# A change to a kernel

A Trainium2 kernel in Tile for eight cores. Each change is traced through the code before it is run; then its result is given, and at the end why.

## The inputs

From the reference program:

~~~python
D_MODEL = 1024
BATCH = 1
SEQ = 512
DEPTH = 1
HEAD_DIM = 64
RMS_EPS = 1e-6
DSWA_PATTERNS = ((128, 1), (512, 4), (2048, 16))
DSWA_HEADS_PER_GROUP = 4
DSWA_HEADS = len(DSWA_PATTERNS) * DSWA_HEADS_PER_GROUP
DSWA_BLOCK = 128
A_WIDTH = DSWA_HEADS * HEAD_DIM
GLA_HEADS = 4
GLA_DK = D_MODEL // 2 // GLA_HEADS
GLA_DV = D_MODEL // GLA_HEADS
GLA_GATE_RANK = 16
GLA_TAU = 16.0
GLA_CHUNK = 64
DSA_HEADS = 12
IDX_HEADS = 8
IDX_DIM = 64
IDX_TOPK = 256
DSA_QBLOCK = 128
REL_BUCKETS = 32
REL_MAX_DIST = 2048
N_BIAS_HEADS = DSWA_HEADS + DSA_HEADS
D_FF = -(-8 * D_MODEL // (3 * 256)) * 256
PLE_DIM = 256
_IN_WIDTHS = (
    A_WIDTH, A_WIDTH, A_WIDTH,
    GLA_HEADS * GLA_DK, GLA_HEADS * GLA_DK,
    GLA_HEADS * GLA_DV, GLA_HEADS * GLA_DV, GLA_GATE_RANK,
    DSA_HEADS * HEAD_DIM, HEAD_DIM, HEAD_DIM,
    IDX_HEADS * IDX_DIM, IDX_DIM, IDX_HEADS,
)
N_IN = sum(_IN_WIDTHS)
kernel_name = "hybrid_dswa_gla_dsa_gated_block"
_drawn_inputs = setup_float32
def setup_float32(seed: int = 0) -> dict:
    key = jax.random.key(0)
    ks = iter(jax.random.split(key, 32))
    def nrm(shape, scale):
        return jax.random.normal(next(ks), shape, jnp.float32) * scale
    def gain(shape):
        return 1.0 + nrm(shape, 0.05)
    D = D_MODEL
    return {
        "x": nrm((BATCH, SEQ, D), 1.0),
        "p": nrm((DEPTH, BATCH, SEQ, PLE_DIM), 1.0),
        "rel_bias": nrm((REL_BUCKETS, N_BIAS_HEADS), 0.2),
        "norm_mix": gain((DEPTH, D)),
        "w_in": nrm((DEPTH, D, N_IN), D ** -0.5),
        "qn_a": gain((DEPTH, HEAD_DIM)),
        "kn_a": gain((DEPTH, HEAD_DIM)),
        "qn_c": gain((DEPTH, HEAD_DIM)),
        "kn_c": gain((DEPTH, HEAD_DIM)),
        "w_alpha2": nrm((DEPTH, GLA_GATE_RANK, GLA_HEADS * GLA_DK), GLA_GATE_RANK ** -0.5),
        "b_alpha": nrm((DEPTH, GLA_HEADS * GLA_DK), 0.1),
        "gla_norm": gain((DEPTH, GLA_DV)),
        "w_out_a": nrm((DEPTH, DSWA_HEADS_PER_GROUP * HEAD_DIM, D), (DSWA_HEADS_PER_GROUP * HEAD_DIM) ** -0.5),
        "w_out_b": nrm((DEPTH, GLA_HEADS * GLA_DV, D), (GLA_HEADS * GLA_DV) ** -0.5),
        "w_out_c": nrm((DEPTH, DSA_HEADS * HEAD_DIM, D), (DSA_HEADS * HEAD_DIM) ** -0.5),
        "w_gate": nrm((DEPTH, D, 3 * D), D ** -0.5),
        "b_gate": nrm((DEPTH, 3 * D), 0.1),
        "w_o": nrm((DEPTH, D, D), D ** -0.5),
        "norm_ffn": gain((DEPTH, D)),
        "w_ffn_gate": nrm((DEPTH, D, D_FF), D ** -0.5),
        "w_ffn_up": nrm((DEPTH, D, D_FF), D ** -0.5),
        "w_ffn_down": nrm((DEPTH, D_FF, D), D_FF ** -0.5),
        "norm_ple": gain((DEPTH, D)),
        "w_ple_gate": nrm((DEPTH, D, D), D ** -0.5),
        "w_ple_proj": nrm((DEPTH, PLE_DIM, D), PLE_DIM ** -0.5),
    }
def setup_float32(seed=0):
    import zlib
    import numpy as np
    out = dict(_drawn_inputs(seed))
    spreads = {}
    factors = {'qn_a': 8.0,
     'kn_a': 8.0,
     'qn_c': 8.0,
     'kn_c': 8.0,
     'b_alpha': 3.862,
     'gla_norm': 3.583,
     'b_gate': 4.271,
     'norm_ple': 22.812,
     'rel_bias': 4.822}
    for name, (base, spread) in spreads.items():
        noise = np.random.default_rng([zlib.crc32(name.encode()), seed]).standard_normal(out[name].shape)
        drawn = base * np.exp(spread * noise) if base else spread * noise
        out[name] = __import__('jax').numpy.asarray(drawn.astype(out[name].dtype))
    for name, factor in factors.items():
        out[name] = (out[name] * factor).astype(out[name].dtype)
    return out
def setup_inputs():
    return {k: jnp.asarray(v).astype(jnp.bfloat16) for k, v in setup_float32(0).items()}
~~~

## The kernel

This version passes the check below. Parts that the changes do not touch are left out, as marked.

~~~python
import math
import ml_dtypes
import numpy as np
import concourse.bass as bass
from concourse import mybir
BF = mybir.dt.bfloat16
F32 = mybir.dt.float32
AF = mybir.ActivationFunctionType
ALU = mybir.AluOpType
AX = mybir.AxisListType
NEG = -1e30
GROUPS = [list(range(8))]
EPS = 1e-6
# ... lines 14 to 24 left out
TW = 2112
# ... lines 26 to 41 left out
def kernel(tc, ins, outs):
    nc = tc.nc
    out = outs[0]
    V, S, P, T, Y = nc.vector, nc.scalar, nc.gpsimd, nc.tensor, nc.sync
# ... lines 46 to 63 left out
    with contextlib.ExitStack() as es:
        W = es.enter_context(tc.tile_pool(name="w", bufs=1))
        R8 = es.enter_context(tc.tile_pool(name="r8", bufs=8))
        R = es.enter_context(tc.tile_pool(name="r", bufs=2))
        PS = es.enter_context(tc.tile_pool(name="ps", bufs=6, space=bass.MemoryType.PSUM))
        PT = es.enter_context(tc.tile_pool(name="pt", bufs=2, space=bass.MemoryType.PSUM))
# ... lines 70 to 78 left out
        def at(shape, name, dt=BF):
            if name in B1:
                return R8.tile(shape, dt, name=name, tag="b1")
            if name in B2:
                return R.tile(shape, dt, name=name, tag="rst")
            return W.tile(shape, dt, name=name, tag=TAGS.get(name, name))
        def ps(name="ps"):
            return PS.tile([128, 512], F32, name=name, tag="ps")
        def pst(name="pst"):
            return PT.tile([128, 1024], BF, name=name, tag="pt")
        def psq_(name):
            return PT.tile([128, 512], F32, name=name, tag="pt")
        dma_log = []
        hold = []
        def wdma(out, in_):
            d = Y.dma_start(out=out, in_=in_)
            for e in hold:
                tc.add_manual_dep(d.ins, e.ins.name, mybir.DependencyInfo(mybir.DependencyClass.Sync, mybir.DependencyReason.DATA), reason="behind the exchange")
            size = 1
            for n in out.shape:
                size *= n
            dma_log.append((d, size))
            ahead = 0
            for e, sz in reversed(dma_log[:-1]):
                ahead += sz
                if ahead >= 4 * 65536 * 2:
                    tc.add_manual_dep(d.ins, e.ins.name, mybir.DependencyInfo(mybir.DependencyClass.Sync, mybir.DependencyReason.DATA), reason="bounded queue")
                    break
        xo = wt([64, 1024], "xo")
        Y.dma_start(out=xo[:], in_=x_d[bass.ds(pid * 64, 64), :])
        cst = wt([128, 384], "cst")
        S.dma_start(out=cst[:], in_=c_cst[:, :])
        idb, jb, gm = cst[:, 0:128], cst[:, 128:256], cst[:, 256:384]
        gcol = wt([128, 3, 8], "gcol")
        S.dma_start(out=gcol[:, 0, :], in_=bass.AP(ins["norm_mix"], 0, [[1, 128], [128, 8]]))
        wc = wt([128, 8, 1480], "wc")
        wc_src = w_in[:, 5392:6872].rearrange("(k p) n -> p k n", p=128)
        for c0, c1 in ((1408, 1480), (896, 1408), (768, 896)):
            Y.dma_start(out=wc[:, :, c0:c1], in_=wc_src[:, :, c0:c1])
        wal = wt([128, 8, 16], "wal")
        Y.dma_start(out=wal[:], in_=w_in[:, 5376:5392].rearrange("(k p) n -> p k n", p=128))
        cm = wt([128, 256], "cm")
        for hf in range(2):
            Y.dma_start(out=cm[64 * hf:64 * hf + 64, :], in_=bass.AP(c_cm, 448 - 64 * pid + 256 * hf, [[1, 64], [1, 256]]))
        oh = wt([33, TW], "oh")
        Y.dma_start(out=oh[:, TC0:TC1], in_=c_g0[:, bass.ds(2 - 2 * pp, 1022)])
        Y.dma_start(out=oh[:, TC1:TCC], in_=c_g12[:, :])
        Y.dma_start(out=oh[:, TCC:TW], in_=c_cc[:, bass.ds(448 - 64 * pid, 578)])
        rb = wt([33, 16], "rb")
        V.memset(rb[:], 0.0)
        colb = wt([128, 16], "colb")
        V.memset(colb[:], 0.0)
        V.memset(rb[32:33, :], 1.0)
        Y.dma_start(out=rb[0:32, 0:3], in_=ins["rel_bias"][:, 0:12].rearrange("b (g h) -> b g h", h=4)[:, :, bass.ds(hh, 1)].rearrange("b g o -> b (g o)"))
        Y.dma_start(out=rb[0:32, 3:15], in_=ins["rel_bias"][:, 12:24])
        wa2 = wt([16, 128], "wa2")
        Y.dma_start(out=wa2[:], in_=ins["w_alpha2"][0][:, bass.ds(hh * 128, 128)])
        wab = wt([128, 8704], "wab")
        wb = wab[:, 0:4096].rearrange("p (j k n) -> p j k n", j=4, k=8)
# ... lines 138 to 145 stand in the diff
                wdma(tile_[:, k:k + step], v[:, k:k + step])
        ones = wt([128, 128], "ones")
        P.memset(ones[:], 1.0)
        onesf = wt([64, 128], "onesf", F32)
        P.memset(onesf[:], 1.0)
        mhalf = wt([128, 1], "mhalf", F32)
        P.memset(mhalf[:], -0.5)
# ... lines 153 to 155 left out
        iif = wt([128, 64], "iif", F32)
        P.tensor_copy(iif[0:64, :], idb[0:64, 0:64])
        P.tensor_copy(iif[64:128, :], idb[64:128, 64:128])
# ... lines 159 to 161 left out
        P.tensor_scalar(out=id2[:], in0=idb[:], scalar1=2.0, scalar2=None, op0=ALU.mult)
        iib = wt([128, 2, 128], "iib")
        P.memset(iib[:], 0.0)
        jj = wt([64, 128], "jj", F32)
        def rsqrt(out_ap, in_ap, n, scale, parts, eng=None):
            tmp = R.tile([128, 16], F32, name="rsm", tag="rsm")
            if eng is None:
                S.activation(tmp[0:parts, 0:n], in_ap, AF.Copy, scale=scale)
                P.tensor_scalar(out=tmp[0:parts, 0:n], in0=tmp[0:parts, 0:n], scalar1=EPS, scalar2=None, op0=ALU.add)
                P.tensor_tensor(out=out_ap, in0=tmp[0:parts, 0:n], in1=mhalf[0:parts, :].to_broadcast([parts, n]), op=ALU.pow)
            else:
                eng.tensor_scalar(out=tmp[0:parts, 0:n], in0=in_ap, scalar1=scale, scalar2=EPS, op0=ALU.mult, op1=ALU.add)
                P.tensor_tensor(out=out_ap, in0=tmp[0:parts, 0:n], in1=mhalf[0:parts, :].to_broadcast([parts, n]), op=ALU.pow)
        def row_bcast(rs, n, name, eng=None):
            dg = R.tile([64, 4, 64], F32, name="dg_" + name, tag="dg")
            (eng or P).tensor_tensor(out=dg[:, 0:n, :], in0=iif[0:64, :].unsqueeze(1).to_broadcast([64, n, 64]), in1=rs.unsqueeze(2).to_broadcast([64, n, 64]), op=ALU.mult)
            pb = ps("pbc_" + name)
            T.matmul(pb[:, 0:64 * n], onesf[:], dg[:, 0:n, :], start=True, stop=True)
            return pb
# ... lines 181 to 191 left out
        for h in range(2):
            sl = slice(4 * h, 4 * h + 4)
# ... lines 194 to 197 left out
        for h in range(2):
            sl = slice(4 * h, 4 * h + 4)
# ... lines 200 to 209 left out
        def proj_own(dst, col0, m, rev=True):
# ... lines 211 to 222 left out
        V.tensor_tensor(out=ikf[:], in0=pki[:, 0:64], in1=rsbI[:], op=ALU.mult)
        mI = at([128, 2, 64], "mI")
        V.tensor_copy(mI[:, 0, :], ikf[:])
        V.tensor_tensor(out=mI[:, 1, :], in0=ikf[:], in1=mI[:, 0, :], op=ALU.subtract)
        xgn = xgf[:, :, ::-1]
        uo1 = at([128, 8, 64], "uo1")
        V.tensor_tensor(out=uo1[:], in0=xgn, in1=rsbI[:].unsqueeze(1).to_broadcast([128, 8, 64]), op=ALU.mult)
        rs2 = at([64, 1], "rs2", F32)
        V.scalar_tensor_tensor(out=rs2[:], in0=rso[:], scalar=1.0 / 64, in1=rso[:], op0=ALU.mult, op1=ALU.mult)
# ... lines 232 to 235 left out
        for k in range(8):
            for s in range(2):
                for e in range(2):
                    T.matmul(pw[64 * e:64 * e + 64, 0:8], uo[:, k, s, :], wc[:, k, 1472:1480], start=(k == 0 and s == 0), stop=(k == 7 and s == 1))
# ... lines 240 to 246 left out
        uG = at([128, 8, 8, 64], "uG")
        alT = at([16, 8, 64], "alT")
        iqn = at([128, 2, 256], "iqn")
        S.copy(iqn[:, 0, :], pq[:, 0:256])
        V.tensor_tensor(out=iqn[:, 1, :], in0=pq[:, 0:256], in1=iqn[:, 0, :], op=ALU.subtract)
# ... lines 252 to 256 left out
        iws = at([128, 4], "iws", F32)
        for e in range(2):
            V.tensor_copy(iws[64 * e:64 * e + 64, :], pw[64 * e:64 * e + 64, 0:8].rearrange("p (t e) -> p t e", e=2)[:, :, e])
        rsr = at([128, 2], "rsr", F32)
        V.tensor_copy(rsr[:, 0:1], prr[:, 0:1])
        V.scalar_tensor_tensor(out=rsr[:, 1:2], in0=rsr[:, 0:1], scalar=1.0 / 64, in1=rsr[:, 0:1], op0=ALU.mult, op1=ALU.mult)
        uTR = at([128, 8, 768], "uTR")
        uT = uTR[:, :, 0:512]
        uR = uTR[:, :, 512:768].rearrange("p k (f t) -> p k f t", f=2)
        colf = wt([128, 16], "colf", F32)
        nba = at([128, 1], "nba", F32)
        with tc.collective(replica_groups=GROUPS, shared_outs=[ika[:], uG[:], alT[:]], sems=3) as cc:
            sems = cc.sems
            incs = [cc.remote_dma_broadcast_einops(ika[:].rearrange("p r s c -> p r (s c)"), mI[:].rearrange("p s c -> p (s c)"), remote_sem=sems[0], repeat="R p f -> S p R f"),
                    cc.remote_dma_broadcast_einops(uG[:].rearrange("p r k c -> p r (k c)"), uo1[:].rearrange("p k c -> p (k c)"), remote_sem=sems[1], repeat="R p f -> S p R f")]
            col(ins["qn_c"], 0, 0, 0, two, 128)
            incs.append(cc.remote_dma_broadcast_einops(alT[:], alo[:], remote_sem=sems[2], repeat="R p f -> S p R f"))
# ... lines 274 to 289 stand in the diff
        pk = ps("pk")
        proj_hi(pk[0:64, 0:64], 768, 64, rev=False)
        proj_hi(pk[0:64, 64:128], 832, 64, rev=False)
        tabs = at([16, TW], "tabs")
        def table(j, pb):
# ... lines 295 to 309 stand in the diff
        sqk = at([64, 64], "sqk")
# ... lines 311 to 328 stand in the diff
        def top(r0, r1, *between):
            between = list(between)
            for r in range(r0, r1):
                V.max(vals[:, 8 * r + 1:8 * r + 9], cur[0])
                if between:
                    between.pop(0)()
                if r < 15:
                    nxt = work[:, r % 2, :]
                    V.match_replace(out=nxt, in_to_replace=vals[:, 8 * r + 1:8 * r + 9], in_values=cur[0], imm_value=-3e38)
                    cur[0] = nxt
                if between:
# ... lines 340 to 362 stand in the diff
        wa_src = w_in[:, 0:2304].rearrange("(k p) (t s) -> p k t s", p=128, s=256)
        def load_wa(d, t):
            wdma(wa[:, :, d, :], wa_src[:, :, t, bass.ds(hh * 64, 64)])
# ... lines 366 to 383 stand in the diff
            for g in range(2):
                Y.dma_start(out=biasA[:, r, 512 + 128 * g:640 + 128 * g], in_=tab_ap((1 + g) * TW + TC1 + 256 * g, [[1, 128], [1, 128]]))
        wg = wt([128, 8, 384], "wg")
        wg_src = ins["w_gate"][0][:, bass.ds(pid * 384, 384)].rearrange("(k p) n -> p k n", p=128)
        for k in range(0, 8, 2):
            wdma(wg[:, k:k + 2], wg_src[:, k:k + 2])
# ... lines 390 to 417 stand in the diff
        en = bpack[:, 4, :]
        S.activation(en, bcum, AF.Exp, scale=1.0 / 16)
        S.activation(ep, bcum, AF.Exp, scale=-1.0 / 16)
        top(7, 8)
        kin = at([128, 512], "kin")
        qin = at([128, 512], "qin")
# ... lines 424 to 448 stand in the diff
                sl = slice(64 * e, 64 * e + 64)
                T.matmul(psq[sl, t:t + 1], sqq[sl, t * 64:(t + 1) * 64], ones[sl, 0:1], start=True, stop=True)
# ... lines 451 to 480 stand in the diff
        stb = at([128, 7, 128], "stb")
        def st_step(n):
            a, b = n // 2, n % 2
            if n == 0:
# ... lines 485 to 509 stand in the diff
        rG = at([128, 8, 3, 64], "rG")
# ... lines 511 to 518 stand in the diff
        def add_C(t):
            P.tensor_tensor(out=LC[:, t, :], in0=LC[:, t, :], in1=biasC[:, t, :], op=ALU.add)
        def logits_C(t):
            pl = psq_("plC")
            T.matmul(pl[:], qT2[:, t, :, :], kT, start=True, stop=True)
            S.activation(LC[:, t, :], pl[:], AF.Copy, scale=rsq[:, t:t + 1])
# ... lines 525 to 564 stand in the diff
        woc = wt([128, 6, 1024], "woc")
        wload(woc, ins["w_out_c"][0], 6, 2)
        woa = wt([128, 2, 1024], "woa")
        wload(woa, ins["w_out_a"][0], 2, 2)
        po = wt([64, 256], "po")
        Y.dma_start(out=po[:], in_=ins["p"][0][0][bass.ds(pid * 64, 64), :])
        oC = at([128, 6, 64], "oC")
        nmC = at([128, 6], "nmC", F32)
# ... lines 573 to 579 stand in the diff
            if t % 3 == 0:
                poCs[t // 3] = ps("poC")
            poC = poCs[t // 3]
            pt = pst("pt_pC")
            for j in range(4):
                T.transpose(pt[:, j * 128:(j + 1) * 128], pCs[t][:, j * 128:(j + 1) * 128], idb[:])
            pTC = R.tile([128, 512], BF, name="pTC", tag="pTC")
            cp(pTC[:], pt[:, 0:512])
            return lambda: [T.matmul(poC[:, (t % 3) * 64:(t % 3) * 64 + 64], pTC[:, j * 128:(j + 1) * 128], vC[:, j, :], start=(j == 0), stop=(j == 3)) for j in range(4)]
        oCrs = {}
        def c_fin(g):
            gs = slice(3 * g, 3 * g + 3)
# ... lines 592 to 594 left out
            V.tensor_tensor(out=oCrs[g][:], in0=poCs[g][:, 0:192].rearrange("p (t d) -> p t d", t=3), in1=lr[:].unsqueeze(2).to_broadcast([128, 3, 64]), op=ALU.mult)
        def c_tr(g):
            gs = slice(3 * g, 3 * g + 3)
            pt = pst("pt_oC")
            for t in range(3):
                T.transpose(pt[0:64, t * 128:(t + 1) * 128], oCrs[g][:, t, :], idb[:])
            ptv = pt[0:64, 0:384].rearrange("p (t e q) -> p t e q", t=3, e=2)
            V.tensor_copy(oC[0:64, gs, :], ptv[:, :, 0, ::-1])
            S.copy(oC[64:128, gs, :], ptv[:, :, 1, ::-1])
        mG = at([128, 8, 3, 64], "mG")
        pgts = {}
        def gate_mm(j, k0, k1):
            if j not in pgts:
                pgts[j] = ps("pgate")
            for k in range(k0, k1):
                T.matmul(pgts[j][:], wg[:, k, 128 * j:128 * j + 128], uG[:, :, k, :], start=(k == 0), stop=(k == 7))
        def gate_fin(j):
            S.activation(mG[:, :, j, :], pgts[j][:].rearrange("p (s c) -> p s c", s=8), AF.Tanh, bias=colf[:, 7 + j:8 + j], scale=0.5)
# ... lines 613 to 616 left out
        def a_soft(r):
            pg0 = pg0s[r]
            L = R.tile([128, 768], F32, name="LA", tag="LA")
            nm = R.tile([128, 2], F32, name="nmA", tag="nmA")
            V.tensor_tensor_reduce(out=L[:, 0:512], in0=pg0[:], in1=biasA[:, r, 0:512], scale=-1.0, scalar=3e38, op0=ALU.add, op1=ALU.min, accum_out=nm[:, 0:1])
            V.tensor_tensor_reduce(out=L[:, 512:768], in0=pg12[:, r * 256:(r + 1) * 256], in1=biasA[:, r, 512:768], scale=-1.0, scalar=nm[:, 0:1], op0=ALU.add, op1=ALU.min, accum_out=nm[:, 1:2])
            pAx = at([128, 768], "pAx%d" % r)
            S.activation(pAx[:], L[:], AF.Exp, bias=nm[:, 1:2], scale=-1.0, accum_out=lA[:, r:r + 1])
            pAs.append(pAx)
        def a_out(r, cp):
            pt = pst("pt_pA")
            for j in range(6):
                T.transpose(pt[:, j * 128:(j + 1) * 128], pAs[r][:, j * 128:(j + 1) * 128], idb[:])
            pTA = R.tile([128, 768], BF, name="pTA", tag="pTA")
            cp(pTA[:], pt[:, 0:768])
            vi = [0, 1, 2, 3, 4 + 2 * r, 5 + 2 * r]
            return lambda: [T.matmul(poA[:, r * 64:r * 64 + 64], pTA[:, j * 128:(j + 1) * 128], vA[:, vi[j], :], start=(j == 0), stop=(j == 5)) for j in range(6)]
# ... lines 634 to 639 left out
                    T.matmul(pys[j][:, f * 64:(f + 1) * 64], w_[:, k, f * 128:(f + 1) * 128], o_[:, k, :], start=(k == 0), stop=(k == kn - 1))
        def y_gate(j):
            g = at([128, 8, 64], "yg%d" % j)
            for h in range(2):
# ... lines 644 to 653 stand in the diff
            for i, n, m_ in ((1, 2, jb), (2, 3, idb), (3, 4, idb)):
                T.transpose(ptq[64:128, 256 * i + r * 128:256 * i + 128 + r * 128], nA[:, 5 * r + n, :], m_[:])
# ... lines 656 to 664 stand in the diff
        V.tensor_scalar(out=qkB[:], in0=ptk[0:64, 0:512], scalar1=colf[0:64, 3:4], scalar2=None, op0=ALU.mult)
        poT = ps("poT")
        for a in range(4):
            T.matmul(poT[:, a * 128:(a + 1) * 128], vB[:, a, :], attT[:, a, :], start=True, stop=False)
            for b in range(2):
# ... lines 670 to 678 stand in the diff
            T.matmul(pg0s[r][:], qkA[0:64, r * 128:(r + 1) * 128], qkB[:], start=True, stop=True)
        a_log(0)
        pg12 = ps("pg12")
        for r in range(2):
            rs_ = slice(r * 128, r * 128 + 128)
# ... lines 684 to 739 stand in the diff
        gate_fin(2)
        incG = cc.remote_dma_broadcast_einops(rG[:].rearrange("p s j c -> p s (j c)"), mG[:].rearrange("p s j c -> p s (j c)"), remote_sem=semG, rearrange="R p S f -> S p R f")
        o5()
        c_tr(0)
# ... lines 744 to 746 left out
        V.tensor_reduce(out=ssB[:], in_=rBv[0:64, :, :, 64:66], axis=AX.XY, op=ALU.add)
# ... lines 748 to 750 left out
        dgB = R.tile([64, 4, 64], F32, name="dg_B", tag="dg")
        V.tensor_tensor(out=dgB[:], in0=iif[0:64, :].unsqueeze(1).to_broadcast([64, 4, 64]), in1=rsB[:].unsqueeze(2).to_broadcast([64, 4, 64]), op=ALU.mult)
        c_tr(1)
        pbB = ps("pbc_B")
        T.matmul(pbB[:, 0:256], onesf[:], dgB[:], start=True, stop=True)
# ... lines 756 to 769 left out
        wdma(wfd[0:96, 2, :], ins["w_ffn_down"][0][bass.ds(pid * 352 + 256, 96), :])
# ... lines 771 to 779 left out
        V.tensor_tensor(out=GAB[:], in0=yga[:], in1=ygb[:], op=ALU.add)
        GT = at([128, 8, 64], "GT")
        ygc = at([128, 8, 64], "yg2")
        for h in range(2):
            pyc = ps("pyc")
            sl = slice(4 * h, 4 * h + 4)
# ... lines 786 to 793 left out
        for k0 in (0, 4):
# ... lines 795 to 798 left out
        def row_stats(sq, nm_, scale, fill=None):
# ... lines 800 to 808 left out
            pb = ps("pbc_" + nm_)
# ... lines 810 to 820 left out
        with tc.collective(replica_groups=GROUPS, shared_outs=[fT[0], fT[1], rsbA[:]], sems=3) as cc:
            sems = cc.sems
            incs = []
            for h in range(2):
                sl = slice(4 * h, 4 * h + 4)
# ... lines 826 to 828 left out
                incs.append(cc.remote_dma_broadcast_einops(fT[h].rearrange("p s k c -> p s (k c)"), fo[:, sl].rearrange("p k c -> p (k c)"), remote_sem=sems[h], repeat="R p f -> S p R f"))
# ... lines 830 to 832 left out
            pb = row_stats(sqf, "f", 0.5, lambda: warm(5))
            rsm = at([128, 64], "rsmf", F32)
            V.tensor_copy(rsm[:], pb[:, 0:64])
            incs.append(cc.remote_dma_broadcast_einops(rsbA[:], rsm[:], remote_sem=sems[2], repeat="R p f -> S p R f"))
# ... lines 837 to 878 left out
        with tc.collective(replica_groups=GROUPS, shared_outs=[mrD[:, 1, 512 * a:512 * b] for a, b in pieces], sems=3) as cc:
            sems = cc.sems
            incs = []
            for i, (a, b) in enumerate(pieces):
# ... lines 883 to 892 left out
                incs.append(cc.remote_dma_broadcast_einops(rDs[i].rearrange(flat), mDs[i].rearrange(flat), remote_sem=sems[i], rearrange="R p S f -> S p R f"))
            pt = pst("pt_p")
# ... lines 895 to 944 left out
        with tc.collective(replica_groups=GROUPS, shared_outs=[oAll[:, 1024 * a:1024 * b] for a, b in outs_], sems=3) as cc:
            sems = cc.sems
            incs = []
            for i, (a, b) in enumerate(outs_):
# ... lines 949 to 953 left out
                pt = pst("pt_o")
# ... lines 955 to 957 left out
                incs.append(cc.remote_dma_broadcast_einops(oAs[i], oR[:, 128 * a:128 * b], remote_sem=sems[i], repeat="R p f -> S p R f"))
# ... lines 959 to 962 left out
~~~

## The check

Each version is built for the chip and then run in the instruction-level simulator with its race detector on. The run must end, and the outputs must be finite and agree with the reference within bounds. A version can fail by a data race, a semaphore race, a deadlock, NaN or inf, wrong values, a read of memory that it has not written, or a refusal by the build. The simulator fills memory that was never written with NaN and refuses most reads of bytes that still belong to an earlier tile. Tile gives a tile its slot at its first write; tiles of one tag take their slots in the order in which the code first writes them, while other ready work may be reordered; a deadlock over slots is found when the kernel is built. The race detector takes semaphore waits and drains, with what follows from them, as order. Queue order serves between TensorE's matmuls and transposes, except in the row-tile case below; on another engine it does not order a compute instruction's write after an earlier compute instruction's read, whatever the distance. It also counts as data races, when nothing orders them, two engines on one PSUM bank and 32-partition quadrant, reads included; two matmuls from different row tiles of one tiling mode into one bank and quadrant; and two Pool instructions in which different Q7 cores both read or both write the same 16 partitions, the cores being counted from each operand's start partition. A wait on an engine's compute instruction covers its earlier compute instructions. Most reads of SBUF or PSUM bytes last written under another tensor's name are refused, padding included.

## Change 1, to the kernel above

~~~diff
--- before.py
+++ after.py
@@ -138,8 +138,6 @@
         wa = wab[:, 4096:8704].rearrange("p (k t s) -> p k t s", k=8, t=9)
         for j, off in enumerate([hh * 128 + 2304, hh * 128 + 2816, hh * 256 + pp * 128 + 3328, hh * 256 + pp * 128 + 4352]):
             wdma(wb[:, j], w_in[:, bass.ds(off, 128)].rearrange("(k p) n -> p k n", p=128))
-        for k in range(0, 8, 4):
-            wdma(wc[:, k:k + 4, 0:768], wc_src[:, k:k + 4, 0:768])
         def wload(tile_, src, kk_, step):
             v = src.rearrange("(k p) n -> p k n", p=128)
             for k in range(0, kk_, step):
@@ -274,16 +272,19 @@
             for i, t_ in enumerate([ika, uG, alT]):
                 cc.wait_inc(sems[i], incs[i], acquire=[t_[:]])
         acc = at([128, 2, 512], "acc", F32)
+        iifw = at([128, 4, 64], "iifw", F32)
+        V.tensor_tensor(out=iifw[:], in0=iif[:].unsqueeze(1).to_broadcast([128, 4, 64]), in1=iws[:].unsqueeze(2).to_broadcast([128, 4, 64]), op=ALU.mult)
+        rls = []
         for t in range(4):
             pi = ps("pidx")
             for s in range(2):
                 T.matmul(pi[:], iqs[:, t, :, :], ika[:, :, s, :], start=(s == 0), stop=(s == 1))
-            rl = R.tile([128, 512], F32, name="rl", tag="LA")
-            S.activation(rl[:], pi[:], AF.Relu)
-            if t == 0:
-                V.tensor_scalar(out=acc[:, 0, :], in0=rl[:], scalar1=iws[:, 0:1], scalar2=None, op0=ALU.mult)
+            rl = acc[:, t, :] if t < 2 else R.tile([128, 512], F32, name="rl", tag="LA")[:]
+            if t % 2 == 0:
+                S.activation(rl, pi[:], AF.Relu)
             else:
-                V.scalar_tensor_tensor(out=acc[:, t % 2, :], in0=rl[:], scalar=iws[:, t:t + 1], in1=acc[:, (t + 1) % 2, :], op0=ALU.mult, op1=ALU.add)
+                V.tensor_scalar(out=rl, in0=pi[:], scalar1=0.0, scalar2=None, op0=ALU.max)
+            rls.append(rl)
         def proj_hi(dst, col0, m, rev=True):
             for k in range(8):
                 T.matmul(dst, wc[:, k, col0:col0 + m], uo[:, k, 0, :] if rev else uo[:, k, 0, ::-1], start=(k == 0), stop=(k == 7))
@@ -295,15 +296,10 @@
             n = min(512, TW - 512 * j)
             T.matmul(pb[0:16, 0:n], rb[:], oh[:, 512 * j:512 * j + n], start=True, stop=True)
             S.copy(tabs[:, 512 * j:512 * j + n], pb[0:16, 0:n])
-        for j in range(3):
-            table(j, ps("pb"))
         pss_ = ps("pscore")
-        pbq = ps("pbq")
-        def proj_q(k0, k1):
-            for k in range(k0, k1):
-                T.matmul(pbq[:], wb[:, 0, k, :], uG[:, :, k, :], start=(k == 0), stop=(k == 7))
-        for hf in range(2):
-            T.matmul(pss_[64 * hf:64 * hf + 64, 0:256], iif[:], acc[:, 1, 256 * hf:256 * hf + 256], start=True, stop=True)
+        for t in range(4):
+            for hf in range(2):
+                T.matmul(pss_[64 * hf:64 * hf + 64, 0:256], iifw[:, t, :], rls[t][:, 256 * hf:256 * hf + 256], start=(t == 0), stop=(t == 3))
         score = at([128, 256], "score", F32)
         V.tensor_tensor(out=score[:], in0=pss_[:, 0:256], in1=cm[:], op=ALU.add)
         mk = at([64, 128], "mk")
@@ -311,18 +307,25 @@
         S.activation(sqk[:], pk[0:64, 0:64], AF.Square)
         pssk = psq_("pssk")
         T.matmul(pssk[0:64, 0:1], sqk[:], ones[0:64, 0:1], start=True, stop=True)
+        pbq = ps("pbq")
+        def proj_q(k0, k1):
+            for k in range(k0, k1):
+                T.matmul(pbq[:], wb[:, 0, k, :], uG[:, :, k, :], start=(k == 0), stop=(k == 7))
         def copy_uT(k):
             P.tensor_copy(uT[:, k:k + 2, :].rearrange("p k (r c) -> p k r c", r=8), uG[:, :, k:k + 2, :].rearrange("p r k c -> p k r c"))
-        rsk = at([64, 1], "rsk", F32)
-        copy_uT(0)
         P.tensor_copy(colf[:, 6:7], colb[:, 6:7])
         P.tensor_scalar(out=nba[:], in0=colb[:, 6:7], scalar1=-1.0, scalar2=None, op0=ALU.mult)
         P.tensor_copy(colf[:, 1:2], colb[:, 1:2])
+        P.tensor_scalar(out=colf[:, 0:1], in0=colb[:, 0:1], scalar1=0.125, scalar2=None, op0=ALU.mult)
+        rsk = at([64, 1], "rsk", F32)
+        copy_uT(0)
         rsqrt(rsk[:], pssk[0:64, 0:1], 1, rs2[:, 0:1], 64)
         P.tensor_tensor(out=rsk[:], in0=rsk[:], in1=rso[:], op=ALU.mult)
         dgk = R.tile([64, 4, 64], F32, name="dg_k", tag="dg")
         P.tensor_tensor(out=dgk[:, 0:1, :], in0=iif[0:64, :].unsqueeze(1).to_broadcast([64, 1, 64]), in1=rsk[:].unsqueeze(2).to_broadcast([64, 1, 64]), op=ALU.mult)
         copy_uT(2)
+        kg = at([64, 64], "kg", F32)
+        S.activation(kg[:], pk[0:64, 0:64], AF.Copy, scale=colf[0:64, 1:2])
         vals = at([128, 129], "vals", F32)
         work = at([128, 2, 256], "work", F32)
         cur = [score[:]]
@@ -340,23 +343,19 @@
                     between.pop(0)()
         top(0, 1, lambda: V.memset(vals[:, 0:1], 3e38), lambda: V.tensor_tensor(out=mk[:, 64:128], in0=pk[0:64, 64:128], in1=rsbI[0:64, :], op=ALU.mult))
         proj_q(0, 4)
-        kg = at([64, 64], "kg", F32)
-        S.activation(kg[:], pk[0:64, 0:64], AF.Copy, scale=colf[0:64, 1:2])
         pz = ps("pz")
         T.matmul(pz[:], wa2[:], alT[:].rearrange("p r c -> p (r c)"), start=True, stop=True)
-        zab = bpack_ab = None
         bpack = at([128, 5, 512], "bpack", F32)
         zab = bpack[:, 0, :]
+        zmn = bpack[:, 1, :]
         S.activation(zab, pz[:], AF.Abs, bias=colf[:, 6:7])
         S.activation(zab, zab, AF.Exp, scale=-1.0)
-        zmn = bpack[:, 1, :]
         S.activation(zmn, pz[:], AF.Relu, bias=nba[:, 0:1], scale=-1.0)
         proj_q(4, 8)
-        for j in range(3, 5):
-            table(j, psq_("pb"))
         S.activation(zab, zab, AF.Ln, bias=1.0)
+        pbk_ = psq_("pbc_k")
+        T.matmul(pbk_[:, 0:64], onesf[:], dgk[:, 0:1, :], start=True, stop=True)
         tabd = DR.tile([16, TW], BF, name="tabd")
-        Y.dma_start(out=tabd[:], in_=tabs[:])
         td = tabd[:]
         def tab_ap(off, dims):
             return bass.AP(td.tensor, off + td.offset, dims)
@@ -366,18 +365,30 @@
         def ycol(src, off, dst_p, c, dims, n):
             Y.dma_start(out=colb[dst_p:dst_p + n, c:c + 1], in_=bass.AP(src, off, dims + [[1, 1]]))
         wa_order = list(enumerate([0, 1, 2, 5, 4, 7, 8, 3, 6]))
-        for d, t in wa_order[:4]:
+        for d, t in wa_order[:7]:
+            load_wa(d, t)
+        for k in range(0, 8, 4):
+            wdma(wc[:, k:k + 4, 0:768], wc_src[:, k:k + 4, 0:768])
+        for d, t in wa_order[7:]:
             load_wa(d, t)
         ycol(ins["qn_a"], 0, 0, 2, two, 128)
         ycol(ins["kn_a"], 0, 0, 3, two, 128)
         ycol(ins["gla_norm"], pp * 128, 0, 5, [[1, 128]], 128)
-        for d, t in wa_order[4:7]:
-            load_wa(d, t)
+        def proj_all(dst, lhs):
+            for k in range(8):
+                T.matmul(dst, lhs(k), uG[:, :, k, :], start=(k == 0), stop=(k == 7))
+        pbk = ps("pbk")
+        proj_all(pbk[:], lambda k: wb[:, 1, k, :])
+        for j in range(2):
+            table(j, psq_("pb"))
+        pr = ps("pbr")
+        proj_all(pr[:], lambda k: wb[:, 3, k, :])
+        for j in range(2, 5):
+            table(j, psq_("pb"))
+        Y.dma_start(out=tabd[:], in_=tabs[:])
         biasC = at([128, 6, 512], "biasC")
         for e in range(2):
             Y.dma_start(out=biasC[64 * e:64 * e + 64], in_=tab_ap((3 + e) * TW + TCC, [[1, 64], [2 * TW, 6], [1, 512]]))
-        for d, t in wa_order[7:]:
-            load_wa(d, t)
         biasA = at([128, 2, 768], "biasA")
         for r in range(2):
             Y.dma_start(out=biasA[:, r, 0:512], in_=tab_ap(TC0 + 1 - r, [[4, 128], [1, 512]]))
@@ -390,28 +401,18 @@
         Y.dma_start(out=colb[:, 7:10], in_=bass.AP(ins["b_gate"], pid * 384, [[1, 128], [128, 3]]))
         Y.dma_start(out=gcol[:, 1, :], in_=bass.AP(ins["norm_ffn"], 0, [[1, 128], [128, 8]]))
         Y.dma_start(out=gcol[:, 2, :], in_=bass.AP(ins["norm_ple"], 0, [[1, 128], [128, 8]]))
-        def proj_all(dst, lhs):
-            for k in range(8):
-                T.matmul(dst, lhs(k), uG[:, :, k, :], start=(k == 0), stop=(k == 7))
-        pbk_ = psq_("pbc_k")
-        T.matmul(pbk_[:, 0:64], onesf[:], dgk[:, 0:1, :], start=True, stop=True)
-        pbk = ps("pbk")
-        proj_all(pbk[:], lambda k: wb[:, 1, k, :])
-        pr = ps("pbr")
-        proj_all(pr[:], lambda k: wb[:, 3, k, :])
-        top(1, 4)
+        top(1, 5)
         V.tensor_tensor(out=mk[:, 0:64], in0=pbk_[0:64, 0:64], in1=kg[:], op=ALU.mult)
         kva = at([64, 8, 128], "kva")
         copy_uT(4)
+        copy_uT(6)
         cmk = tc.collective(replica_groups=GROUPS, shared_outs=[kva[:]], sems=1)
         cck = cmk.__enter__()
         (semk,) = cck.sems
         inck = cck.remote_dma_broadcast_einops(kva[:], mk[:], remote_sem=semk, repeat="R p f -> S p R f")
         P.tensor_tensor(out=zmn, in0=zmn, in1=zab, op=ALU.add)
-        copy_uT(6)
-        P.tensor_scalar(out=colf[:, 0:1], in0=colb[:, 0:1], scalar1=0.125, scalar2=None, op0=ALU.mult)
         P.tensor_copy(uR, uT.rearrange("p k (t f) -> p k f t", f=4)[:, :, bass.ds(gpp * 2, 2), :])
-        top(4, 7)
+        top(5, 7)
         bcum = bpack[:, 2, :]
         V.tensor_tensor_scan(out=bcum, data0=scm[:], data1=zmn, initial=0.0, op0=ALU.mult, op1=ALU.add)
         ep = bpack[:, 3, :]
@@ -424,25 +425,81 @@
         V.tensor_tensor(out=kin[:], in0=pbk[:], in1=en, op=ALU.mult)
         top(8, 9)
         V.scalar_tensor_tensor(out=qin[:], in0=pbq[:], scalar=128 ** -0.5, in1=ep, op0=ALU.mult, op1=ALU.mult)
-        top(9, 12)
+        top(9, 13)
         vB = at([128, 4, 128], "vB")
         pv = ps("pbv")
         for a in range(4):
             for k in range(8):
                 T.matmul(pv[:, a * 128:(a + 1) * 128], uT[:, k, a * 128:(a + 1) * 128], wb[:, 2, k, :], start=(k == 0), stop=(k == 7))
-        pcq = ps("pcq")
-        for t in range(6):
-            proj_hi(pcq[:, t * 64:(t + 1) * 64], t * 128, 128)
         th = bpack[:, 2, :]
         S.activation(th, pr[:], AF.Tanh, scale=0.5)
         S.copy(vB[:], pv[:].rearrange("p (a d) -> p a d", a=4))
-        sqq = at([128, 384], "sqq")
-        S.activation(sqq[:], pcq[:, 0:384], AF.Square)
+        prb = at([128, 512], "prb")
+        S.copy(prb[:], pr[:])
         kend = at([128, 8, 64], "kend")
         P.tensor_tensor(out=kend[:], in0=kin[:].rearrange("p (n c) -> p n c", n=8), in1=ep[:, 63::64].unsqueeze(2).to_broadcast([128, 8, 64]), op=ALU.mult)
+        P.tensor_scalar(out=colf[:, 2:3], in0=colb[:, 2:3], scalar1=0.125, scalar2=None, op0=ALU.mult)
+        P.tensor_copy(colf[:, 3:4], colb[:, 3:4])
+        P.tensor_scalar(out=colf[:, 5:6], in0=colb[:, 5:6], scalar1=0.5, scalar2=None, op0=ALU.mult)
+        pA = [ps("pA0"), None]
+        sqA = at([128, 14, 64], "sqA")
+        vA = at([128, 8, 64], "vA")
+        ssA = at([128, 14], "ssA", F32)
+        rA = at([128, 14], "rA", F32)
+        nA = at([128, 14, 64], "nA")
+        def proj_A(r, d0, d1):
+            for k in range(8):
+                T.matmul(pA[r][:, 64 * d0:64 * d1], uR[:, k, r, :], wa[:, k, d0:d1, :], start=(k == 0), stop=(k == 7))
+        def sq_A(r):
+            S.activation(sqA[:, 5 * r:5 * r + 5, :], pA[r][:, 0:320].rearrange("p (t d) -> p t d", t=5), AF.Square)
+            S.copy(vA[:, 4 + 2 * r:6 + 2 * r, :], pA[r][:, 320:448].rearrange("p (t d) -> p t d", t=2))
+        def norm_A(t0, t1, tmp):
+            n = t1 - t0
+            P.tensor_tensor(out=rA[:, t0:t1], in0=tmp[:, 0:n], in1=mhalf[:].to_broadcast([128, n]), op=ALU.pow)
+        def ssum_A(t0, t1):
+            n = t1 - t0
+            V.tensor_reduce(out=ssA[:, t0:t1], in_=sqA[:, t0:t1], axis=AX.X, op=ALU.add)
+            tmp = R.tile([128, 16], F32, name="rsm", tag="rsm")
+            V.tensor_scalar(out=tmp[:, 0:n], in0=ssA[:, t0:t1], scalar1=1.0 / 64, scalar2=EPS, op0=ALU.mult, op1=ALU.add)
+            norm_A(t0, t1, tmp)
+        def nrm(r):
+            V.tensor_tensor(out=nA[:, 5 * r:5 * r + 5, :], in0=pA[r][:, 0:320].rearrange("p (t d) -> p t d", t=5), in1=rA[:, 5 * r:5 * r + 5].unsqueeze(2).to_broadcast([128, 5, 64]), op=ALU.mult)
+        proj_A(0, 0, 7)
         patt = ps("patt")
         for a in range(4):
             T.matmul(patt[:, a * 128:(a + 1) * 128], kin[:, a * 128:(a + 1) * 128], qin[:, a * 128:(a + 1) * 128], start=True, stop=True)
+        pA[1] = ps("pA1")
+        proj_A(1, 0, 7)
+        kendT = at([128, 4, 128], "kendT")
+        pt = pst("pt_ke")
+        for a in range(4):
+            T.transpose(pt[:, a * 128:(a + 1) * 128], kend[:, 2 * a:2 * a + 2, :], idb[:])
+        sq_A(0)
+        S.copy(kendT[:], pt[:, 0:512].rearrange("p (a d) -> p a d", a=4))
+        attT = at([128, 4, 128], "attT")
+        S.copy(attT[:], patt[:].rearrange("p (a d) -> p a d", a=4))
+        sq_A(1)
+        S.activation(th, th, AF.Copy, bias=1.0)
+        pcq = psq_("pcq")
+        for t in range(6):
+            proj_hi(pcq[:, t * 64:(t + 1) * 64], t * 128, 128)
+        pkv = [ps("pkv0"), ps("pkv1")]
+        for n in range(7):
+            a, b = n // 2, n % 2
+            T.matmul(pkv[b][:, a * 128:(a + 1) * 128], kendT[64 * b:64 * b + 64, a, :], vB[64 * b:64 * b + 64, a, :], start=True, stop=True)
+        sqq = at([128, 384], "sqq")
+        S.activation(sqq[:], pcq[:, 0:384], AF.Square)
+        qT2 = at([64, 6, 2, 64], "qT2")
+        for e in range(2):
+            sl = slice(64 * e, 64 * e + 64)
+            S.activation(qT2[:, :, e, :], pcq[sl, 0:384].rearrange("p (t q) -> p t q", t=6), AF.Copy, scale=colf[sl, 0:1])
+        P.tensor_tensor(out=attT[:], in0=attT[:], in1=gm[:].unsqueeze(1).to_broadcast([128, 4, 128]), op=ALU.mult)
+        pA4 = ps("pA4")
+        pA4v = pA4[:].rearrange("p (a t d) -> p a t d", a=4, t=2)
+        def proj_A4(a):
+            for k in range(8):
+                T.matmul(pA4[:, a * 128:(a + 1) * 128], uT[:, k, a * 128:(a + 1) * 128], wa[:, k, 7:9, :], start=(k == 0), stop=(k == 7))
+        proj_A4(0)
         psq = psq_("pssq")
         for t in range(6):
             for e in range(2):
@@ -451,30 +508,15 @@
         rsq = at([128, 6], "rsq", F32)
         rsm_q = R.tile([128, 16], F32, name="rsm", tag="rsm")
         S.activation(rsm_q[:, 0:6], psq[:, 0:6], AF.Copy, scale=rsr[:, 1:2])
-        qT2 = at([64, 6, 2, 64], "qT2")
-        for e in range(2):
-            sl = slice(64 * e, 64 * e + 64)
-            S.activation(qT2[:, :, e, :], pcq[sl, 0:384].rearrange("p (t q) -> p t q", t=6), AF.Copy, scale=colf[sl, 0:1])
-        kendT = at([128, 4, 128], "kendT")
-        pt = pst("pt_ke")
-        for a in range(4):
-            T.transpose(pt[:, a * 128:(a + 1) * 128], kend[:, 2 * a:2 * a + 2, :], idb[:])
-        S.copy(kendT[:], pt[:, 0:512].rearrange("p (a d) -> p a d", a=4))
-        attT = at([128, 4, 128], "attT")
-        S.copy(attT[:], patt[:].rearrange("p (a d) -> p a d", a=4))
+        for a in range(1, 4):
+            proj_A4(a)
+        ssum_A(0, 10)
         P.tensor_scalar(out=rsm_q[:, 0:6], in0=rsm_q[:, 0:6], scalar1=EPS, scalar2=None, op0=ALU.add)
         P.tensor_tensor(out=rsq[:], in0=rsm_q[:, 0:6], in1=mhalf[:].to_broadcast([128, 6]), op=ALU.pow)
         P.tensor_scalar(out=rsq[:], in0=rsq[:], scalar1=rsr[:, 0:1], scalar2=None, op0=ALU.mult)
-        P.tensor_tensor(out=attT[:], in0=attT[:], in1=gm[:].unsqueeze(1).to_broadcast([128, 4, 128]), op=ALU.mult)
-        pkv = [ps("pkv0"), ps("pkv1")]
-        for n in range(7):
-            a, b = n // 2, n % 2
-            T.matmul(pkv[b][:, a * 128:(a + 1) * 128], kendT[64 * b:64 * b + 64, a, :], vB[64 * b:64 * b + 64, a, :], start=True, stop=True)
-        prb = at([128, 512], "prb")
-        S.copy(prb[:], pr[:])
-        S.activation(th, th, AF.Copy, bias=1.0)
+        S.activation(sqA[:, 10:14, :], pA4v[:, :, 0, :], AF.Square)
+        S.copy(vA[:, 0:4, :], pA4v[:, :, 1, :])
         sr = bpack[:, 4, :]
-        P.tensor_tensor(out=sr, in0=th, in1=prb[:], op=ALU.mult)
         cck.wait_inc(semk, inck, acquire=[kva[:]])
         cmk.__exit__(None, None, None)
         stf = bpack[:, 0:2, :].rearrange("p a c -> p (a c)")[:, 0:896].rearrange("p (n d) -> p n d", n=7)
@@ -485,25 +527,7 @@
                 V.tensor_copy(stf[:, 0, :], pkv[0][:, 0:128])
             else:
                 V.scalar_tensor_tensor(out=stf[:, n, :], in0=stf[:, n - 1, :], scalar=ep[:, 64 * n + 63:64 * n + 64], in1=pkv[b][:, a * 128:(a + 1) * 128], op0=ALU.mult, op1=ALU.add)
-        top(12, 16, *[lambda n=n: st_step(n) for n in range(7)])
-        P.tensor_scalar(out=colf[:, 2:3], in0=colb[:, 2:3], scalar1=0.125, scalar2=None, op0=ALU.mult)
-        P.tensor_copy(colf[:, 3:4], colb[:, 3:4])
-        P.tensor_scalar(out=colf[:, 5:6], in0=colb[:, 5:6], scalar1=0.5, scalar2=None, op0=ALU.mult)
-        pA = [ps("pA0"), ps("pA1")]
-        sqA = at([128, 14, 64], "sqA")
-        vA = at([128, 8, 64], "vA")
-        ssA = at([128, 14], "ssA", F32)
-        rA = at([128, 14], "rA", F32)
-        nA = at([128, 14, 64], "nA")
-        def proj_A(r, d0, d1):
-            for k in range(8):
-                T.matmul(pA[r][:, 64 * d0:64 * d1], uR[:, k, r, :], wa[:, k, d0:d1, :], start=(k == 0), stop=(k == 7))
-        def norm_A(t0, t1):
-            n = t1 - t0
-            V.tensor_reduce(out=ssA[:, t0:t1], in_=sqA[:, t0:t1], axis=AX.X, op=ALU.add)
-            tmp = R.tile([128, 16], F32, name="rsm", tag="rsm")
-            V.tensor_scalar(out=tmp[:, 0:n], in0=ssA[:, t0:t1], scalar1=1.0 / 64, scalar2=EPS, op0=ALU.mult, op1=ALU.add)
-            P.tensor_tensor(out=rA[:, t0:t1], in0=tmp[:, 0:n], in1=mhalf[:].to_broadcast([128, n]), op=ALU.pow)
+        top(13, 16, lambda: st_step(0), lambda: st_step(1), lambda: nrm(0), lambda: st_step(2), lambda: nrm(1))
         mB = at([128, 8, 66], "mB")
         sqo = at([128, 512], "sqo")
         rB = at([128, 8, 66], "rB")
@@ -511,8 +535,6 @@
         rcA = at([64, 8, 32], "rcA")
         mA = at([64, 8, 2, 16], "mA")
         P.memset(mB[64:128, :, 64:66], 0.0)
-        proj_A(0, 0, 4)
-        proj_A(1, 0, 4)
         kT = kva[:, :, 0:64]
         LC = at([128, 6, 512], "LC", F32)
         vC = at([128, 4, 64], "vC")
@@ -525,40 +547,32 @@
             add_C(t)
         logits_C(0)
         logits_C(1)
+        P.tensor_tensor(out=sr, in0=th, in1=prb[:], op=ALU.mult)
+        oth = at([128, 129], "oth", F32)
+        V.tensor_copy(oth[0:64, :], vals[64:128, :])
+        V.tensor_copy(oth[64:128, :], vals[0:64, :])
+        st_step(3)
+        mn = at([128, 129], "mn", F32)
+        V.tensor_tensor(out=mn[:], in0=vals[:], in1=oth[:, 128::-1], op=ALU.min)
+        st_step(4)
+        thr = at([128, 1], "thr", F32)
+        V.tensor_reduce(out=thr[:], in_=mn[:], axis=AX.X, op=ALU.max)
+        st_step(5)
+        selm = at([128, 256], "selm")
+        V.tensor_scalar(out=selm[:], in0=score[:], scalar1=thr[:, 0:1], scalar2=NEG, op0=ALU.is_lt, op1=ALU.mult)
+        st_step(6)
+        pm = ps("pmask")
+        for hf in range(2):
+            T.matmul(pm[:, 256 * hf:256 * hf + 256], iib[:, hf, :], selm[:], start=True, stop=True)
+        pmS = at([128, 512], "pmS")
+        S.copy(pmS[:], pm[:])
+        ssum_A(10, 14)
         logits_C(2)
-        for r in range(2):
-            proj_A(r, 4, 7)
-            S.activation(sqA[:, 5 * r:5 * r + 5, :], pA[r][:, 0:320].rearrange("p (t d) -> p t d", t=5), AF.Square)
-            S.copy(vA[:, 4 + 2 * r:6 + 2 * r, :], pA[r][:, 320:448].rearrange("p (t d) -> p t d", t=2))
-        logits_C(3)
         pt = pst("pt_v")
         for a in range(8):
             pb_ = 64 * (a % 2)
             T.transpose(pt[pb_:pb_ + 64, (a // 2) * 64:(a // 2) * 64 + 64], kva[:, a, 64:128], idb[0:64, 0:64])
         S.copy(vC[:], pt[:, 0:256].rearrange("p (a d) -> p a d", a=4))
-        pA4 = ps("pA4")
-        pA4v = pA4[:].rearrange("p (a t d) -> p a t d", a=4, t=2)
-        def proj_A4(a):
-            for k in range(8):
-                T.matmul(pA4[:, a * 128:(a + 1) * 128], uT[:, k, a * 128:(a + 1) * 128], wa[:, k, 7:9, :], start=(k == 0), stop=(k == 7))
-        proj_A4(0)
-        oth = at([128, 129], "oth", F32)
-        V.tensor_copy(oth[0:64, :], vals[64:128, :])
-        V.tensor_copy(oth[64:128, :], vals[0:64, :])
-        mn = at([128, 129], "mn", F32)
-        V.tensor_tensor(out=mn[:], in0=vals[:], in1=oth[:, 128::-1], op=ALU.min)
-        thr = at([128, 1], "thr", F32)
-        V.tensor_reduce(out=thr[:], in_=mn[:], axis=AX.X, op=ALU.max)
-        selm = at([128, 256], "selm")
-        V.tensor_scalar(out=selm[:], in0=score[:], scalar1=thr[:, 0:1], scalar2=NEG, op0=ALU.is_lt, op1=ALU.mult)
-        norm_A(0, 10)
-        pm = ps("pmask")
-        for hf in range(2):
-            T.matmul(pm[:, 256 * hf:256 * hf + 256], iib[:, hf, :], selm[:], start=True, stop=True)
-        for a in range(1, 4):
-            proj_A4(a)
-        S.activation(sqA[:, 10:14, :], pA4v[:, :, 0, :], AF.Square)
-        S.copy(vA[:, 0:4, :], pA4v[:, :, 1, :])
         S.copy(stb[:], stf)
         wob = wt([128, 8, 1024], "wob")
         wload(wob, ins["w_out_b"][0], 8, 2)
@@ -573,7 +587,7 @@
         lC = at([128, 6], "lC", F32)
         pCs, poCs = {}, {}
         def c_soft(t):
-            V.tensor_tensor_reduce(out=LC[:, t, :], in0=LC[:, t, :], in1=pm[:], scale=-1.0, scalar=3e38, op0=ALU.add, op1=ALU.min, accum_out=nmC[:, t:t + 1])
+            V.tensor_tensor_reduce(out=LC[:, t, :], in0=LC[:, t, :], in1=pmS[:], scale=-1.0, scalar=3e38, op0=ALU.add, op1=ALU.min, accum_out=nmC[:, t:t + 1])
             pCs[t] = biasC[:, t, :]
             S.activation(pCs[t], LC[:, t, :], AF.Exp, bias=nmC[:, t:t + 1], scale=-1.0, accum_out=lC[:, t:t + 1])
         def c_out(t, cp):
@@ -644,10 +658,7 @@
                 V.scalar_tensor_tensor(out=g[:, 4 * h:4 * h + 4], in0=rGv[:, 8 * j + 4 * h:8 * j + 4 * h + 4, :], scalar=1.0, in1=pys[j][:, 256 * h:256 * h + 256].rearrange("p (s c) -> p s c", s=4), op0=ALU.add, op1=ALU.mult)
             return g
         c_soft(0)
-        for r in range(2):
-            V.tensor_tensor(out=nA[:, 5 * r:5 * r + 5, :], in0=pA[r][:, 0:320].rearrange("p (t d) -> p t d", t=5), in1=rA[:, 5 * r:5 * r + 5].unsqueeze(2).to_broadcast([128, 5, 64]), op=ALU.mult)
-        norm_A(10, 14)
-        gate_mm(0, 0, 2)
+        gate_mm(0, 0, 3)
         ptq = pst("pt_aq")
         for r in range(2):
             T.transpose(ptq[:, r * 128:(r + 1) * 128], nA[:, 5 * r:5 * r + 2, :], jb[:])
@@ -656,9 +667,9 @@
         S.activation(qkA[:, 0:256], ptq[:, 0:256], AF.Copy, scale=colf[:, 2:3])
         S.activation(qkA[64:128, 256:512], ptq[64:128, 256:512], AF.Copy, scale=colf[64:128, 2:3])
         S.activation(qkA[64:128, 512:1024], ptq[64:128, 512:1024], AF.Copy, scale=colf[64:128, 3:4])
+        V.tensor_tensor(out=nA[:, 10:14, :], in0=pA4v[:, :, 0, :], in1=rA[:, 10:14].unsqueeze(2).to_broadcast([128, 4, 64]), op=ALU.mult)
         c_soft(1)
-        V.tensor_tensor(out=nA[:, 10:14, :], in0=pA4v[:, :, 0, :], in1=rA[:, 10:14].unsqueeze(2).to_broadcast([128, 4, 64]), op=ALU.mult)
-        gate_mm(0, 2, 4)
+        gate_mm(0, 3, 5)
         ptk = pst("pt_ak")
         for a in range(4):
             T.transpose(ptk[0:64, a * 128:(a + 1) * 128], nA[:, 10 + a, :], idb[:])
@@ -670,9 +681,7 @@
                 n = 2 * a + b
                 if n >= 1:
                     T.matmul(poT[:, n * 64:(n + 1) * 64], stb[:, n - 1, :], qin[:, n * 64:(n + 1) * 64], start=False, stop=(b == 1))
-        S.activation(sqo[:], poT[:], AF.Square)
-        c_soft(2)
-        o0 = c_out(0, V.tensor_copy)
+        gate_mm(0, 5, 8)
         pg0s = {}
         def a_log(r):
             pg0s[r] = ps("pg0")
@@ -684,56 +693,61 @@
             T.matmul(pg12[:, r * 256:r * 256 + 128], qkA[64:128, rs_], qkA[64:128, 768 + r * 128:896 + r * 128], start=True, stop=True)
             T.matmul(pg12[:, r * 256 + 128:r * 256 + 256], qkA[64:128, 256 + r * 128:384 + r * 128], qkA[64:128, 512 + r * 128:640 + r * 128], start=True, stop=True)
         a_log(1)
+        o0 = c_out(0, V.tensor_copy)
         a_soft(0)
+        S.activation(sqo[:], poT[:], AF.Square)
+        logits_C(3)
+        gate_mm(1, 0, 2)
         o0()
-        logits_C(4)
         a_soft(1)
         pso = psq_("psso")
         for s in range(8):
             T.matmul(pso[0:64, s:s + 1], sqo[:, 64 * s:64 * s + 64], ones[:, 0:1], start=True, stop=True)
-        gate_mm(0, 4, 6)
+        logits_C(4)
         V.tensor_copy(mB[0:64, :, 64], pso[0:64, 0:8])
         V.tensor_tensor(out=mB[0:64, :, 65], in0=pso[0:64, 0:8], in1=mB[0:64, :, 64], op=ALU.subtract)
         V.scalar_tensor_tensor(out=mB[:, :, 0:64], in0=poT[:].rearrange("p (s c) -> p s c", s=8), scalar=colf[:, 5:6], in1=sr.rearrange("p (s c) -> p s c", s=8), op0=ALU.mult, op1=ALU.mult)
+        P.tensor_scalar(out=colf[:, 7:10], in0=colb[:, 7:10], scalar1=0.5, scalar2=None, op0=ALU.mult)
         cm_ = tc.collective(replica_groups=GROUPS, shared_outs=[rB[:], rG[:], rcA[:]], sems=3)
         cc = cm_.__enter__()
         semB, semG, semA = cc.sems
         incB = cc.remote_dma_broadcast_einops(rB[:], mB[:], remote_sem=semB, rearrange="R p S f -> S p R f")
-        P.tensor_scalar(out=colf[:, 7:10], in0=colb[:, 7:10], scalar1=0.5, scalar2=None, op0=ALU.mult)
-        logits_C(5)
-        gate_mm(0, 6, 8)
+        c_soft(2)
+        gate_mm(1, 2, 4)
+        x0 = a_out(0, S.copy)
         poA = ps("poA")
-        x0 = a_out(0, S.copy)
-        c_soft(3)
+        gate_fin(0)
         o1 = c_out(1, V.tensor_copy)
-        gate_fin(0)
         x0()
+        gate_mm(1, 4, 5)
         x1 = a_out(1, V.tensor_copy)
         o1()
-        gate_mm(1, 0, 2)
+        c_soft(3)
+        logits_C(5)
+        gate_mm(1, 5, 6)
         x1()
-        c_soft(4)
         lrA = at([128, 2], "lrA", F32)
         V.reciprocal(lrA[:], lA[:])
         oAr = at([128, 2, 64], "oAr")
         V.tensor_tensor(out=oAr[:], in0=poA[:, 0:128].rearrange("p (r d) -> p r d", r=2), in1=lrA[:].unsqueeze(2).to_broadcast([128, 2, 64]), op=ALU.mult)
         o2 = c_out(2, V.tensor_copy)
-        gate_mm(1, 2, 4)
         ptoA = pst("pt_oA")
         for r in range(2):
             T.transpose(ptoA[0:64, r * 128:(r + 1) * 128], oAr[:, r, :], jb[:])
         V.tensor_copy(mA[:], ptoA[0:64, 0:256].rearrange("p (r s t) -> p s r t", r=2, s=8))
         incA = cc.remote_dma_broadcast_einops(rcA[:], mA[:].rearrange("p s r t -> p s (r t)"), remote_sem=semA, rearrange="R p S f -> S p R f")
+        c_soft(4)
+        c_soft(5)
         o2()
-        c_soft(5)
+        gate_mm(1, 6, 8)
+        gate_fin(1)
         o3 = c_out(3, V.tensor_copy)
-        gate_mm(1, 4, 8)
-        gate_fin(1)
+        gate_mm(2, 0, 2)
         o3()
         c_fin(0)
-        gate_mm(2, 0, 3)
+        gate_mm(2, 2, 4)
         o4 = c_out(4, V.tensor_copy)
-        gate_mm(2, 3, 6)
+        gate_mm(2, 4, 6)
         o4()
         o5 = c_out(5, V.tensor_copy)
         gate_mm(2, 6, 8)
~~~

### Trace

**Step 1. Hunks in order.**
- Weight load: the two `wdma` calls for `wc[:, :, 0:768]` leave the early position.
- Index scores: new `iifw` (F32, 1 KiB a partition). `rls` holds `acc[:,0]`, `acc[:,1]` and two tiles of tag "LA". Relu alternates S and V.
- Score matmuls: four steps accumulate in `pss_`. Three tables and `pbq` leave this place.
- `colf` columns 0, 1, 6 and `nba` are prepared earlier; `kg` moves ahead of `top(0, 1)`.
- `pbc_k` moves up. The `tabd` DMA moves behind all five tables, which now use tag "pt".
- `wc` is loaded after seven `wa` loads; `pbk` and `pbr` projections move up.
- `top` is re-split; `copy_uT(6)` moves.
- The A projections, squares and sums move before `top(13, 16)`; `pcq` becomes a "pt" tile.
- New `pmS` (bf16, 1 KiB) replaces PSUM `pm` in `c_soft`.
- The tail re-interleaves `logits_C`, `gate_mm`, `c_soft`, `a_out`, `c_out`.

**Step 2. Does the late `wc` load arrive after a reader?** Columns 0:768 are read by `proj_hi(pcq[...], t * 128, 128)`, t = 0..5, last columns 640:768. The `wdma` of k 0:4 and 4:8 is written well above that. `pk` reads 768:832 and 832:896, loaded by the kept piece `(768, 896)`; `pw` reads 1472:1480. Tile tracks the load against its reader. The manual edges go only to earlier DMAs or to `hold` entries.

**Step 3. Score algebra.** Old: acc = Σ relu·iws[p,t], then `iif[:]` folds partitions p and p+64. New: `iifw[p,t,j] = iif[p,j]*iws[p,t]`, so out[j,n] = Σ_t Σ_p iif[p,j]·iws[p,t]·rl_t[p,n]. The sum is the same, in F32 on both operands. The weight may be negative, but relu still precedes it.

Are all sources distinct while live? t=0 is `acc[:,0]` (S), t=1 `acc[:,1]` (V), t=2 and t=3 take the two "LA" slots. The next "LA" tile is in `a_soft`, long after the matmuls. `iws` gets both partition halves and `iif` gets both `P.tensor_copy` halves before `iifw` reads them. V's `tensor_scalar` has one PSUM input and an SBUF output, which is legal.

**Step 4. Accumulation flags in `pss_`.** The order is t=0 hf=0 start, t=0 hf=1 start, then t=1..3. hf=0 writes partitions 0:64, hf=1 64:128. The Trainium skill (PSUM) states that a start clears the bank over the written quadrants only, so hf=1's start leaves quadrants 0 and 1 alone. Contraction is 128 rows in every case, so no second row tile enters. This closes.

**Step 5. "ps" slots, six, by first write.** A tile's slot comes at its first matmul, not at `ps()`.
- pidx ×4, `pk`, `pss_`: each pidx is drained by its relu.
- `pbq` (first written in `proj_q(0, 4)`), `pz`, `pbk`, `pbr`: `pk` ends at `mk[:, 64:128]` inside `top(0, 1)`, `pss_` at `score`, `pz` at `zmn`. Live: 3.
- `pv`: 4. `kin`, `qin`, `th`, `vB` and `prb` then empty `pbk`, `pbq`, `pbr` and `pv` before pA0.
- pA0, patt, pA1, pkv0, pkv1, pA4: patt ends at the `attT` copy before pkv0, so five are live at pA4.
- `pm`: pA0 and pA1 end at `nrm`, pkv at `st_step(6)`, all written before it.

**Step 6. Are all callbacks in `top(13, 16, ...)` run?** r=13 pops `st_step(0)` after max and `st_step(1)` after replace. r=14 pops `nrm(0)`, `st_step(2)`. r=15 pops `nrm(1)`. All five run. `nrm` reads `rA`, whose Pool `pow` is written in `ssum_A(0, 10)` above. `st_step(3)` to `(6)` follow in order, each reading `stf[:, n-1]`. The rounds 0-1, 1-5, 5-7, 7-8, 8-9, 9-13, 13-16 cover sixteen without a gap.

**Step 7. "ps" slots in the tail.** Would pgate1, first written before `o0()`, exhaust the six? First writes: pgate0, poT, pg0 (0), pg12, pg0 (1): five, with pA4 already ended by `nA[:, 10:14, :]` and `pm` by `pmS`. `a_soft(0)` is written before `gate_mm(1, 0, 2)` and frees pg0 (0). So pgate1 makes five, and poC (first written in `o0()`) six. `a_soft(1)` then frees pg0 (1) and pg12, `mB` frees poT, `gate_fin(0)` frees pgate0. poA comes at `x0()` with poC and pgate1 live: three. Each release stands above the write that needs it.

**Step 8. "pt" slots, two.** `pbc_k` stays live until `mk[:, 0:64]`, after `top(1, 5)`. Tables 0..4 therefore share the other slot, each emptied by `S.copy(tabs...)` with no dependence on V. Then pt_ke, pcq and pssq pass, each read before the second one after it is written. In the tail, `pso` and plC for t=4 are live together: two. pt_pA follows after V has read `pso`. No slot cycle appears.

**Step 9. `tabd`.** `td = tabd[:]` now precedes the first write. It only takes a handle; every DMA through `tab_ap` is written after `Y.dma_start(out=tabd[:], in_=tabs[:])`, as before. Table widths are 4×512 + 64 = 2112, so every column of `tabs` is filled first.

**Step 10. Scratch and `bpack`.** Tag "rsm" has two slots: `rsm_q` (S) and then the `tmp` of `ssum_A(0, 10)`. The Pool pow reads `tmp`, then Pool finishes `rsm_q`; the tile of `ssum_A(10, 14)` comes later. `sr` is bpack row 4, where `en` was; `kin` read it earlier. `th` takes row 2 after both exponentials. `stf` covers rows 0 and 1 after the scan consumed `zmn`.

**Step 11. Pool and banks.** The moved Pool operations on `colf`, `uT` and `attT` start at partition 0, so cores match. `colf` column 1 is set before `kg`, 2 and 3 before `qkA`, 5 before `mB`, 7:10 before `gate_fin`. Columns 2, 3 and 5 follow their `ycol` loads. pkv[b] takes row tile b in its own bank; `pssq` uses row tile e in quadrants of its own. S and V both read `pk`, pA and pA4, and Tile orders such same-bank pairs within a tensor.

**Step 12. `pmS`.** `iib` picks a row per output (its fill is left out), and `selm` is already bf16. A value of 0 or bf16 NEG loses nothing in the copy. `c_soft` still writes F32 `LC`.

**Step 13. Tail indices.** gate 0: 0-3-5-8; gate 1: 0-2-4-5-6-8; gate 2: 0-2-4-6-8. `logits_C(3)`, `(4)`, `(5)` each precede their `c_soft`. `a_out(0, S.copy)` is called before `poA` is assigned, but only its lambda names `poA`, and `x0()` runs after the assignment.

**Step 14. Weighing.** The contents of `TAGS`, `B1` and `B2` are left out, so shared buffers among the moved names cannot be traced; the printed lines show no cycle. Growth is about 2 KiB and the total cannot be formed. The riskiest new access is pgate1 taking a bank ahead of poC; `a_soft(0)`, written above `gate_mm(1, 0, 2)`, closes it. The forecast is a pass, with a hidden slot deadlock as the main remaining risk.

Verdict before the run: it passes the check (chance of passing: 77 in 100).

### Result

The version passed the check.

## Why change 1 passed

A near version read memory that it had not written, or went out of bounds:

~~~text
concourse.bass_interp.WorkerFailure: Worker process crashed during simulation: 1 (exit code 1), 2 (exit code 1), 3 (exit code 1), 4 (exit code 1), 5 (exit code 1), 6 (exit code 1), 7 (exit code 1), 8 (exit code 1)
Worker 1 raised RuntimeError: Attempt to read data for sbuf tensor tabs_430 (id: 54) accessed memory that's uninitialized
(The other workers' errors are in this exception's `raised`, and on stderr.)
~~~

From that version to this one:

~~~diff
--- before.py
+++ after.py
@@ -375,4 +375,15 @@
         ycol(ins["kn_a"], 0, 0, 3, two, 128)
         ycol(ins["gla_norm"], pp * 128, 0, 5, [[1, 128]], 128)
+        def proj_all(dst, lhs):
+            for k in range(8):
+                T.matmul(dst, lhs(k), uG[:, :, k, :], start=(k == 0), stop=(k == 7))
+        pbk = ps("pbk")
+        proj_all(pbk[:], lambda k: wb[:, 1, k, :])
+        for j in range(2):
+            table(j, psq_("pb"))
+        pr = ps("pbr")
+        proj_all(pr[:], lambda k: wb[:, 3, k, :])
+        for j in range(2, 5):
+            table(j, psq_("pb"))
         Y.dma_start(out=tabd[:], in_=tabs[:])
         biasC = at([128, 6, 512], "biasC")
@@ -391,15 +402,4 @@
         Y.dma_start(out=gcol[:, 1, :], in_=bass.AP(ins["norm_ffn"], 0, [[1, 128], [128, 8]]))
         Y.dma_start(out=gcol[:, 2, :], in_=bass.AP(ins["norm_ple"], 0, [[1, 128], [128, 8]]))
-        def proj_all(dst, lhs):
-            for k in range(8):
-                T.matmul(dst, lhs(k), uG[:, :, k, :], start=(k == 0), stop=(k == 7))
-        pbk = ps("pbk")
-        proj_all(pbk[:], lambda k: wb[:, 1, k, :])
-        for j in range(2):
-            table(j, psq_("pb"))
-        pr = ps("pbr")
-        proj_all(pr[:], lambda k: wb[:, 3, k, :])
-        for j in range(2, 5):
-            table(j, psq_("pb"))
         top(1, 5)
         V.tensor_tensor(out=mk[:, 0:64], in0=pbk_[0:64, 0:64], in1=kg[:], op=ALU.mult)
~~~

The easiest break is the round trip through DRAM. The change takes `Y.dma_start(out=tabd[:], in_=tabs[:])` away from the old table loops and puts it behind new ones. That DMA reads all 2112 columns of `tabs`, whose writer is `S.copy(tabs[:, 512 * j:512 * j + n], pb[0:16, 0:n])` inside `table`. Calls for j = 0 to 4 fill 4×512 + 64 = 2112 columns, and in this version both loops, `range(2)` and `range(2, 5)`, stand above the DMA.

In the near version the same loops stood below it, just before `top(1, 5)`. The message names `tabs_430` as uninitialized; the reader is this DMA, since no other read of `tabs` stands between its `at(...)` call and the late loops. Tile's tracking of RAW, WAR and WAW follows the order in which the code writes accesses. A read written before every writer has nothing to wait for, and the later copies become writes behind it. The rule that refuses the read is stated in the check and borne out by the message.

Taking `td = tabd[:]` early does no harm, because each DMA through `tab_ap` is written after the store. The old kernel was protected by running tables 0 to 2, then 3 and 4, above the store.

The trace in hindsight. Step 9 decided it: it counted 4×512 + 64 = 2112 and put every table copy before the store.

One phrase in step 1 is false: "A projections, squares and sums move before `top(13, 16)`". Of the two sums only `ssum_A(0, 10)` stands there; `ssum_A(10, 14)` comes after `st_step(6)`.

The recounts of PSUM slots, `top` callbacks and `gate_mm` ranges hold. Step 12 rests on the left-out fill of `iib`, and step 14 left `TAGS`, `B1` and `B2` open. For this version the pass settles, in the build and the simulator, the slot deadlock and the unprinted buffer sharing; chip behaviour is not run.

To carry over. When a change moves producers and a DMA that reads their whole tile, check that every producing call, over all its trips, is written above that DMA, since Tile cannot make a read wait for a writer that comes later in the code.
